# A change to a kernel

A Trainium2 kernel in raw Bass for eight cores. Each change is traced through the code before it is run; then its result is given, and at the end why.

## The inputs

From the reference program:

~~~python
D_MODEL = 2048
BATCH = 16
SEQ = 256
DEPTH = 1
DEC_BATCH = 2
DEC_SEQ = 1024
GRID_W = 64
N_DIR = 2
A_W = D_MODEL // 2
B_W = D_MODEL - A_W
DK_A = 128
DV_A = 128
H_A = A_W // DV_A
DV_B = 256
DK_B = DV_B // 2
H_B = B_W // DV_B
CONV_W = 3
CHUNK = 64
FFN = 4 * D_MODEL
EPS = 1e-6
SPLIT_SIZES = (3 * A_W, A_W, N_DIR * H_A, N_DIR * H_A,
               H_B * DK_B, H_B * DK_B, B_W, B_W, N_DIR * H_B, N_DIR * H_B)
PROJ_W = sum(SPLIT_SIZES)
def setup_inputs(seed: int = 0) -> dict:
    key = jax.random.key(seed)
    ks = jax.random.split(key, 32)
    nrm = jax.random.normal
    d = D_MODEL
    dt = jnp.exp(jax.random.uniform(ks[17], (DEPTH, N_DIR, H_A), minval=np.log(1e-3), maxval=np.log(1e-1)))
    return {
        'x_prompt': nrm(ks[0], (BATCH, SEQ, d), jnp.float32),
        'x_sample': nrm(ks[1], (DEC_BATCH, DEC_SEQ, d), jnp.float32),
        'state_delta': 0.05 * nrm(ks[2], (DEC_BATCH, DEPTH, N_DIR, H_A, DK_A, DV_A), jnp.float32),
        'state_mlstm_C': 0.1 * nrm(ks[3], (DEC_BATCH, DEPTH, N_DIR, H_B, DK_B, DV_B), jnp.float32),
        'state_mlstm_n': 0.1 * nrm(ks[4], (DEC_BATCH, DEPTH, N_DIR, H_B, DK_B), jnp.float32),
        'state_mlstm_m': 0.5 * nrm(ks[5], (DEC_BATCH, DEPTH, N_DIR, H_B), jnp.float32),
        'c': nrm(ks[6], (DEC_BATCH, d), jnp.float32),
        'c_ctx': nrm(ks[7], (d,), jnp.float32),
        'w_ada': 0.5 * d ** -0.5 * nrm(ks[8], (DEPTH, d, 6 * d), jnp.float32),
        'b_ada': 0.01 * nrm(ks[9], (DEPTH, 6 * d), jnp.float32),
        'norm_mix_pre': 1.0 + 0.05 * nrm(ks[10], (DEPTH, d), jnp.float32),
        'norm_mix_post': 1.0 + 0.05 * nrm(ks[11], (DEPTH, d), jnp.float32),
        'norm_ffn_pre': 1.0 + 0.05 * nrm(ks[12], (DEPTH, d), jnp.float32),
        'norm_ffn_post': 1.0 + 0.05 * nrm(ks[13], (DEPTH, d), jnp.float32),
        'w_in': d ** -0.5 * nrm(ks[14], (DEPTH, d, PROJ_W), jnp.float32),
        'conv_w': CONV_W ** -0.5 * nrm(ks[15], (DEPTH, 3 * A_W, CONV_W), jnp.float32),
        'a_log': jnp.log(jax.random.uniform(ks[16], (DEPTH, N_DIR, H_A), minval=1.0, maxval=16.0)),
        'dt_bias': dt + jnp.log(-jnp.expm1(-dt)),
        'norm_a': 1.0 + 0.05 * nrm(ks[18], (DEPTH, DV_A), jnp.float32),
        'mlstm_ibias': -1.0 + 0.1 * nrm(ks[19], (DEPTH, N_DIR, H_B), jnp.float32),
        'mlstm_fbias': jax.random.uniform(ks[20], (DEPTH, N_DIR, H_B), minval=3.0, maxval=6.0),
        'norm_b': 1.0 + 0.05 * nrm(ks[21], (DEPTH, DV_B), jnp.float32),
        'w_out': d ** -0.5 * nrm(ks[22], (DEPTH, d, d), jnp.float32),
        'w_ffn1': d ** -0.5 * nrm(ks[23], (DEPTH, d, FFN), jnp.float32),
        'w_ffn2': FFN ** -0.5 * nrm(ks[24], (DEPTH, FFN, d), jnp.float32),
    }
~~~

## The kernel

This version passes the check below. Parts that the changes do not touch are left out, as marked.

~~~python
import numpy as np
import concourse.bass as bass
import concourse.mybir as mybir
from concourse.bass_utils import run_bass_kernel_spmd
F32 = mybir.dt.float32
BF16 = mybir.dt.bfloat16
F32R = mybir.dt.float32r
AF = mybir.ActivationFunctionType
ALU = mybir.AluOpType
AX = mybir.AxisListType
D = 2048
KC = 16
NT = 1280
NE = 512
NO = NT - NE
NTILE = NT // 128
HOFF, HLEN = [0, 512], [512, 256]
FFN = 8192
EPS = 1e-6
BIG = 30000.0
NCORES = 8
NR = 5
QSC = float(128 ** -0.5)
NA = 64
NU = 96
CNAMES = ['ident', 'trif', 'trib', 'onesl', 'onesr', 'maskf', 'maskb', 'm01f', 'm01b']
P_COND, P_BADA, P_NRM, P_CW, P_NAB, P_FLG, P_GP, P_SM, P_MR, NPRM = 0, 32, 128, 192, 264, 267, 269, 317, 325, 328
LANE = [[0, 1, 2, 3, 4, 5, 6, 7], [8, 9, 7, 6, 5, 4, 9, 8]]
# ... lines 29 to 50 left out
def parts(kind):
    return [(512, 1024), (1024, 1280)] if kind in ('q', 'g', 'bq', 'bo0', 'bo1') else [(0, 512), (512, 1024), (1024, 1280)]
def in_row(kinds, h):
    g, at = [], 0
    for kind in kinds:
        for p, (c0, c1) in enumerate(parts(kind)):
            g.append((at // 8, at % 8, 'f%d' % (len(g) % 2), (kind, h, p)))
            at += (c1 - c0) // 128
    return g
# ... lines 60 to 81 left out
def count_fill():
    n = {'f0': 0, 'f1': 0, 'f2': 0}
    pos, bank = {}, {}
    for it in range(-1, 13):
        for s, u, b, g in fill_of(it):
            pos[g] = n[b]
            bank[g] = b
            n[b] += 1
    return pos, bank
FPOS, FBANK = count_fill()
ADA1 = 32
COL = {'q': (0, 1), 'k': (8, 1), 'v': (16, 1), 'g': (24, 1), 'bq': (32, 1), 'bk': (36, 1),
       'bv0': (40, 2), 'bv1': (41, 2), 'bo0': (48, 2), 'bo1': (49, 2)}
def steps_of(g):
    c0, c1 = parts(g[0])[g[2]]
    return (c1 - c0) // 128
def ends():
    e = {}
    for it in range(-1, 11):
        for s, u, b, g in fill_of(it):
            if g[0] in COL:
                at = 8 * (8 * it + s) + u + steps_of(g)
                e.setdefault((at // 8, at % 8), []).append(g)
    return e
ENDED = ends()
def last_uses():
    w = [('out', c, 0, (0,)) for c in range(16)] + [('out', c, 0, (1,)) for c in range(16)]
    w += [('w1', c, 0, (0,)) for c in range(8)]
    for c in range(8, 32):
        w.append(('w1', c, 0, (0, 1)))
        if c % 3 == 1:
            w.append(('w1', c // 3 - 3, 0, (1,)))
    w += [('w2', c, q, (0, 1)) for c in range(16) for q in (1, 0)]
    w += [('w1', c, 0, (0, 1)) for c in range(32, 64)]
    w += [('w2', c, q, (0, 1)) for c in range(14) for q in (2, 3)]
    return w + [('w2', c, q, (p,)) for p in (0, 1) for c in (14, 15) for q in (2, 3)]
LUSE = last_uses()
# ... lines 119 to 137 left out
WL = weight_order()
WI = {k: i for i, (k, at) in enumerate(WL)}
# ... lines 140 to 157 left out
WDONE = used_up()
def build():
    nc = bass.Bass("TRN2", target_bir_lowering=False)
    cat, offs = make_consts()
    NCF = cat.shape[1]
    def din(name, shape):
        return nc.dram_tensor(name, list(shape), F32, kind="ExternalInput").ap()
    def dout(name, shape):
        return nc.dram_tensor(name, list(shape), F32, kind="ExternalOutput").ap()
# ... lines 167 to 177 left out
    st_m = dout("st_m", [8, 5])
    scr_t = nc.dram_tensor("scr_fm", [32, NT], F32)
    scr = scr_t.ap()
    SEMS = {}
    def sem(name):
        if name not in SEMS:
            SEMS[name] = nc.alloc_semaphore(name=name)
        return SEMS[name]
    def sb(name, shape, dtype):
        return nc.alloc_sbuf_tensor(name, list(shape), dtype)
    scopes = []
    def sbs(name, shape, dtype):
        g = nc.sbuf_tensor(name, list(shape), dtype)
        h = g.__enter__()
        scopes[-1].append(g)
        return h
    def close_scope():
        for g in reversed(scopes.pop()):
            g.__exit__(None, None, None)
    PR = sb("prmt", [128, NPRM], F32)
    ONESB = sb("onesb", [128, 128], BF16)
    IDB = sb("identb", [128, 128], BF16)
    EPSC = sb("epsc", [128, 2], F32)
    WB = [sb("wb%d" % i, [128, 16, 128], BF16) for i in range(NR)]
# ... lines 202 to 209 left out
    CF = sbs("cf", [128, NCF], F32)
    hT = sbs("hT", [128, KC, NT], BF16)
    NFL = sbs("nfl", [128, 1], F32)
    CWF = sbs("cwf", [128, 2, 24], F32)
    EM0 = sbs("em0", [128, 8], F32)
    EMF = sbs("emf", [128, 40], F32)
    negA = sbs("negA", [128, 16], F32)
    EG = sbs("eg", [128, NTILE, 2, 24], F32)
    DS = sbs("ds", [128, NTILE, 104], F32)
    OSS = sbs("oss", [128, 6], F32)
    JNK = sbs("jnk", [128, 2, 256], BF16)
    scopes.append([])
    X = sbs("x", [128, KC, NT], F32)
    SQX = [sbs("sqx%d" % i, [128, NT], BF16) for i in range(2)]
    RVX = sbs("rvx", [128, NT], F32)
    close_scope()
    scopes.append([])
    GR = [sbs("graw%d" % i, [128, NO], BF16) for i in range(3)]
    OO = [sbs("oo%d" % i, [128, 6, 128], F32) for i in range(2)]
    OS = sbs("osum", [128, 6, 128], F32)
    STG = [sbs("stg%d" % i, [128, 2, 128], F32) for i in range(2)]
    CIN = [sbs("cin%d" % i, [128, 2, 257], F32) for i in range(2)]
    scopes.append([])
    RAW = [sbs("raw%d" % i, [128, NT], F32) for i in range(2)]
    Y3 = [sbs("ycv%d" % i, [128, NT], F32) for i in range(3)]
    VSB = sbs("vsb", [128, NT], BF16)
    QN = [sbs("qn0", [128, NO], BF16), None]
    KN = [sbs("kn0", [128, NT], BF16), None]
    scopes.append([])
    TZ = sbs("tz", [128, NTILE, 40], F32)
    TG = sbs("tg", [128, NTILE, 40], F32)
    GL = sbs("gl", [128, NTILE, 24], F32)
    LI = sbs("li", [128, NTILE, 8], F32)
    LBT = sbs("lbt", [128, NTILE, 2, 8], F32)
    CS = sbs("cs", [128, NTILE, 24], F32)
    TOT = sbs("tot", [128, NTILE, 2, 24], F32)
    TRX = sbs("trx", [128, NTILE, 72], F32)
    FM = sbs("fm", [32, NT], F32)
    LFT = sbs("lft", [8, NT], F32)
    LIT = sbs("lit", [8, NT], F32)
    CUM = sbs("cum", [8, NT], F32)
    VMX = sbs("vmx", [8, NT], F32)
    ONE8 = sbs("one8", [8, 256], F32)
    MX4 = sbs("mx4", [8, 5], F32)
    MF = sbs("mf", [8, 5], F32)
    EMS = sbs("ems", [8, 5], F32)
    XD = sbs("xd", [8, 8, 5], F32)
    sbs("behind_x", [128, 1280], F32)
    GW = sbs("gw", [128, KC, 48], BF16)
    close_scope()
    SA = [sbs("sa%d" % d, [128, 128], F32) for d in range(2)]
    SAb = [sbs("sab%d" % d, [128, 128], BF16) for d in range(2)]
    UU = [sbs("uu%d" % i, [128, 2, 128], F32) for i in range(2)]
    WT = [sbs("wt%d" % i, [128, 2, 128], BF16) for i in range(2)]
    ATT = [sbs("att%d" % i, [128, 2, 128], BF16) for i in range(3)]
    QG = [sbs("qg%d" % i, [128, 2, 128], BF16) for i in range(3)]
    KD = [sbs("kd%d" % i, [128, 2, 128], BF16) for i in range(3)]
    VN = [sbs("vn%d" % d, [128, 128], BF16) for d in range(2)]
    BC = [sbs("bc%d" % i, [128, 2, 2, 128], F32) for i in range(2)]
    GE = [sbs("ge%d" % i, [128, 2, 4, 128], F32) for i in range(2)]
    KQ = sbs("kkqk", [128, 2, 2, 128], F32)
    MLR = [sbs("mlr%d" % i, [128, 3, 2, 128], F32) for i in range(2)]
    CQP = [sbs("cqp%d" % i, [128, 2, 2, 128], F32) for i in range(2)]
    CHR = [sbs("chr%d" % i, [128, 2, 128], F32) for i in range(2)]
    TTB = sbs("ttb", [128, 2, 128], BF16)
    KBG = [sbs("kbg%d" % i, [128, 2, 128], BF16) for i in range(2)]
    VB = [sbs("vbt%d" % i, [128, 2, 128], BF16) for i in range(2)]
    SD = [sbs("sd%d" % i, [128, 2, 128], F32) for i in range(2)]
    QN[1] = sbs("qn1", [128, NO], BF16)
    KN[1] = sbs("kn1", [128, NT], BF16)
    KT = [sbs("kt%d" % i, [128, NTILE, 128], BF16) for i in range(2)]
    VT = [sbs("vt%d" % i, [128, NTILE, 128], BF16) for i in range(2)]
    close_scope()
    scopes.append([])
    QB = [None, None]
    KBB = [None, None]
    OG = [None, None]
    KTB = [None, None]
    VE = [None, None]
    KBF = sbs("kbf", [128, NT], F32)
    VBR = sbs("vbr", [128, 2, NT], BF16)
    for i in range(2):
        if i == 1:
            HB = [sbs("hb%d" % j, [128, 6, 256], F32) for j in range(2)]
# ... lines 294 to 298 left out
    HS = sbs("hs", [128, 6, 256], F32)
    DW = [sbs("dw%d" % i, [128, 2, 128], BF16) for i in range(2)]
    KP = [sbs("kp%d" % i, [128, 2, 128], BF16) for i in range(2)]
    TM = [sbs("tm%d" % d, [128, 2], F32) for d in range(2)]
    CN = [sbs("cn%d" % d, [128, 257], F32) for d in range(2)]
    CNb = [sbs("cnb%d" % d, [128, 264], BF16) for d in range(2)]
    STGB = [sbs("stgb%d" % i, [128, 2, 257], F32) for i in range(2)]
# ... lines 306 to 310 left out
    FT = sbs("ft", [128, KC, NO], F32)
    RTB = sbs("rtb", [128, 32, NO], BF16)
    RV = [sbs("rv%d" % p, [128, HLEN[p]], F32) for p in range(2)]
    SQT = [sbs("sqt%d" % i, [128, 512], BF16) for i in range(2)]
    RL = [sbs("rl%d" % i, [128, 512], F32) for i in range(2)]
    RLH = [sbs("rlh%d" % i, [128, 512], F32) for i in range(2)]
    close_scope()
    H2 = yT
    PS = {n: nc.alloc_psum_tensor("ps_" + n, [128, 512], F32)
          for n in ('f0', 'f1', 'f2', 'k', 'i', 'j', 's0', 's1')}
    PSD = [PS['s0'], PS['s1']]
    PDC = [PS['i'], PS['j']]
    def cf(name):
        o, n = offs[name]
        return CF[:, o:o + n]
    def par(c0, n=1):
        return PR[:, c0:c0 + n]
    def wb(i):
        return WB[i % NR]
    def rvt(h):
        return RAW[3 * h % 2]
    def sqb(h):
        return RAW[(3 * h + 1) % 2][:].bitcast(BF16)
    def par2(c0, n):
        return PR[:, c0:c0 + n].unsqueeze(2).to_broadcast([128, n, 2])
    def pcol(c0, c1, k):
        return PR[:, c0:c1].unsqueeze(1).to_broadcast([128, k, c1 - c0])
    def tiles(m):
        return (LANE[0][m % 8], LANE[1][m % 8])
    def dirs(m):
        return (0, 0 if m % 8 < 2 else 1)
    def lanes_out(m):
        return (1,) if m % 8 < 4 else (0, 1)
    def outs(d, c):
        return c if d == 1 else 8 * (c // 16) + max(0, c % 16 - 8)
    def own(t, k=1):
        return slice((t - 4) * 128, (t - 4 + k) * 128)
    def opart(p):
        return slice(HOFF[p], HOFF[p] + HLEN[p])
    def evacuated(e, g):
        e.wait_ge(sem(FBANK[g] + '_fr'), FPOS[g] + 1)
    MO = [offs['maskf'][0], offs['maskb'][0]]
    MASKS = CF[:, MO[0]:MO[0] + 768].rearrange("p (d m n) -> p d m n", d=2, m=3)
    GPS = PS['s0'][:, 0:480].rearrange("p (t n) -> p t n", t=NTILE)
    GTR = ['i', 'j', 'f2']
    ADAB = ['k', 's0', 's1', 'f2']
    def sp_first(e):
        e.dma_start(PR[:], prm).then_inc(sem('prm'), 16)
        for q in range(4):
            e.dma_start(X[:, 4 * q:4 * q + 4, :], xT[512 * q:512 * q + 512, :].rearrange("(k p) n -> p k n", p=128)
                        ).then_inc(sem('x%d' % q), 16)
        e.dma_start(CF[:], cst).then_inc(sem('cst'), 16)
    def pool_first(e):
        e.memset(ONESB[:], 1.0)
        e.memset(EPSC[:, 0:1], EPS)
        e.memset(EPSC[:, 1:2], 1.0).then_inc(sem('cons'), 1)
        for i in range(ADA1 + NR):
            if i >= NR:
                e.wait_ge(sem(WDONE[i - NR][0]), WDONE[i - NR][1])
            (kind, c), at = WL[i]
            e.dma_start(wb(i)[:].rearrange("p k n -> p (k n)"), wsrc[kind][c]).then_inc(sem('w%d' % (i % NR)), 16)
            if i == 24:
                e.dma_start(GW[:].rearrange("p k n -> p (k n)"), w_gate).then_inc(sem('gw'), 16)
# ... lines 374 to 421 left out
    def dve_first(e):
# ... lines 423 to 432 left out
        e.wait_ge(sem('cst'), 16)
        e.tensor_copy(IDB[:], cf('ident')).then_inc(sem('idb'), 1)
        e.wait_ge(sem('nega'), 1)
        e.tensor_scalar(negA[:], negA[:], -1.0, None, ALU.mult).then_inc(sem('nega2'), 1)
# ... lines 437 to 453 left out
    def sp_gates(e):
        e.wait_ge(sem('fm'), 3)
        e.dma_start(scr, FM[:]).then_inc(sem('scr'), 16)
        e.wait_ge(sem('mf'), 1)
        e.dma_start(st_m, MF[:]).then_inc(sem('st_m'), 16)
    def pe_gates(e, n, u):
        if (n, u) == (-8, 5):
# ... lines 461 to 479 left out
    def act_gates(e, n, u):
# ... lines 481 to 484 left out
        if (n, u) == (-7, 2):
            e.wait_ge(sem('g_tr'), 1)
            e.activation(FM[:, 0:512], PS['i'][0:32, :], AF.Copy).then_inc(sem('fm'), 1)
            e.activation(FM[:, 512:1024], PS['j'][0:32, :], AF.Copy).then_inc(sem('fm'), 1)
            e.activation(FM[:, 1024:1280], PS['f2'][0:32, 0:256], AF.Copy).then_inc(sem('fm'), 1)
            e.wait_ge(sem('ds'), 1)
            e.activation(EG[:].rearrange("p t c n -> p (t c n)"), TOT[:].rearrange("p t c n -> p (t c n)"), AF.Exp)
# ... lines 492 to 494 left out
            e.activation(DS[:, :, 64:88], DS[:, :, 64:88], AF.Exp)
            e.activation(DS[:, :, 96:104], DS[:, :, 96:104], AF.Exp).then_inc(sem('dse'), 1)
        if (n, u) == (-6, 2):
            e.wait_ge(sem('mf'), 1)
            e.activation(EMS[:], MF[:], AF.Exp, scale=-1.0).then_inc(sem('ems'), 1)
    def dve_gates(e, n, u):
        if (n, u) == (-8, 0):
# ... lines 502 to 509 left out
            e.scalar_tensor_tensor(TZ[:, :, 32:40], GPS[:, :, 40:48], -1.0, pcol(P_GP + 40, P_GP + 48, NTILE),
                                   ALU.mult, ALU.subtract).then_inc(sem('tz'), 1)
        if (n, u) == (-8, 3):
            e.wait_ge(sem('tg'), 3)
# ... lines 514 to 519 left out
        if (n, u) == (-8, 6):
# ... lines 521 to 541 left out
            e.tensor_tensor(DS[:, :, 16:32], CS[:, :, 0:16], LBT[:].rearrange("p t d n -> p t (d n)"), ALU.add)
            e.tensor_tensor(DS[:, :, 80:88], LI[:], CS[:, :, 16:24], ALU.subtract).then_inc(sem('ds0'), 1)
            e.wait_ge(sem('ds0'), 1)
            e.wait_ge(sem('cs'), 2)
# ... lines 546 to 576 left out
        if (n, u) == (-6, 4):
            e.wait_ge(sem('ems'), 1)
            for q in range(5):
                ins = e.tensor_scalar(XD[:, :, q], CF[0:8, offs['ident'][0]:offs['ident'][0] + 8], EMS[:, q:q + 1], None, ALU.mult)
            ins.then_inc(sem('xd'), 1)
        if (n, u) == (-5, 4):
            e.wait_ge(sem('g_em'), 1)
            e.tensor_copy(EMF[:], PS['k'][:, 0:40]).then_inc(sem('emf'), 1)
    SLOTS = range(-8, 102)
    WAT = {}
    for i in range(ADA1 + NR, len(WL)):
        WAT.setdefault(WL[i - NR][1], []).append(i)
    SILU = {(3, 4): ('k', 0), (3, 5): ('q', 0), (3, 6): ('g', 0), (3, 7): ('v', 0), (4, 0): ('g', 1)}
    CWI = [1, 0, 2]
    CONV = {(1, 3): (0, 0), (1, 4): (0, 1), (1, 5): (0, 2), (2, 1): (1, 0), (2, 2): (1, 1), (2, 3): (1, 2),
            (3, 3): (2, 0), (3, 4): (2, 1), (3, 5): (2, 2)}
    FILL = {}
# ... lines 594 to 596 left out
    def sp_mix(e):
        sp_gates(e)
        e.wait_ge(sem('scr'), 16)
        e.wait_ge(sem('dse'), 1)
        for n in SLOTS:
            m = n + 1
            if 0 <= m < NA:
                h = m // 8
                if m >= 2:
                    e.wait_ge(sem('ga'), m - 1)
                    e.wait_ge(sem('geb'), m - 1)
                for d in range(2):
                    src = bass.AP(scr_t, (16 * dirs(m)[d] + 8 + h) * NT + tiles(m)[d] * 128, [[0, 128], [-8 * NT, 2], [1, 128]])
                    e.dma_start(BC[m % 2][:, d], src).then_inc(sem('bc%d' % (m % 2)), 16)
            if -4 <= n < 60 and n % 8 == 4:
                h = n // 8 + 1
                if h >= 2:
                    for d in range(2):
                        e.wait_ge(sem('sd%d' % d), 16 * (h - 2) + 2 + 4 * d)
                e.dma_start(SD[h % 2][:], sdelta[:, h].rearrange("d p n -> p d n")).then_inc(sem('sdl%d' % (h % 2)), 16)
            if 60 <= n < 92 and n % 8 == 4:
                b = n // 8 - 7
                if b >= 2:
# ... lines 620 to 635 left out
    def pool_mix(e):
        for n in SLOTS:
            it, s = n // 8, n % 8
            h = it + 1
            for u in range(8):
# ... lines 641 to 647 left out
                    e.wait_ge(sem('slu'), 3 * h + 2)
                    e.tensor_tensor(sqb(h)[:, 0:NO], Y3[1][:, NE:NT], Y3[1][:, NE:NT], ALU.mult).then_inc(sem('sq'), 1)
                if 0 <= n < NA and u == 3:
                    p = n % 2
                    if n >= 2:
                        e.wait_ge(sem('j_ev'), 6 * (n - 2) + 1)
                    e.wait_ge(sem('kq_sb'), n + 1)
                    e.wait_ge(sem('gea'), n + 1)
                    e.tensor_tensor(MLR[p][:, 0].bitcast(F32R), KQ[:, 0], GE[p][:, :, 0, :], ALU.mult).then_inc(sem('m'), 1)
                    e.tensor_tensor(MLR[p][:, 1].bitcast(F32R), KQ[:, 0], GE[p][:, :, 1, :], ALU.mult)
                    idb = cf('ident').unsqueeze(1).to_broadcast([128, 2, 128])
                    e.tensor_tensor(MLR[p][:, 2].bitcast(F32R), idb, MLR[p][:, 0], ALU.subtract
                                    )._wait_ge(sem('m'), n + 1).then_inc(sem('mlr'), 1)
                if 0 <= n < NA and u == 5:
                    hh, ts = n // 8, tiles(n)
                    if n >= 3:
                        e.wait_ge(sem('kv0'), 2 * (n - 2))
                        e.wait_ge(sem('kv1'), 2 * (n - 2))
                    e.wait_ge(sem('geb'), n + 1)
                    e.wait_ge(sem('qn'), hh + 1)
                    for d in lanes_out(n):
                        ins = e.tensor_tensor(QG[n % 3][:, d, :], QN[hh % 2][:, own(ts[d])], GE[n % 2][:, d, 3, :], ALU.mult)
                    ins.then_inc(sem('qg'), 1)
# ... lines 671 to 763 left out
    def pe_mix(e):
        e.wait_ge(sem('idb'), 1)
        e.wait_ge(sem('mod1'), 4)
        for n in SLOTS:
            if n == -2:
                e.wait_ge(sem('emf'), 1)
                e.wait_ge(sem('dse'), 1)
                e.wait_ge(sem('scr'), 16)
                e.wait_ge(sem('st_m'), 16)
            for u in range(8):
                pe_gates(e, n, u)
                m, ci = n - 2, u // 4
                if 0 <= m < NA and u % 4 == 0:
                    c = 2 * m + ci
                    if ci == 0:
                        e.wait_ge(sem('j_ev'), 6 * m + 6)
                    for d in range(2):
                        e.wait_ge(sem('sd%d' % d), c + 1)
                        e.matmul(PSD[d][:, 0:128], WT[m % 2][:, d, :], SAb[d][:], start=True, stop=True
                                 ).then_inc(sem('ws%d' % d), 1)
                if 0 <= m < NA and u % 4 == 2:
                    c = 2 * m + ci
                    if ci == 0:
                        e.wait_ge(sem('qg'), m + 1)
                        e.wait_ge(sem('ak'), m + 1)
                    for d in range(2):
                        ch = ci if dirs(m)[d] == 0 else 1 - ci
# ... lines 791 to 816 left out
                                 ).then_inc(sem('dc%d' % d), 1)
                m, k = n - 1, u + 1
                if 0 <= m < NA and k <= 6:
                    p = m % 2
                    if k == 1:
                        e.wait_ge(sem('mlr'), m + 1)
                        if m >= 1:
                            e.wait_ge(sem('i_ev'), 6 * m)
                        P, Q = MLR[p][:, 0], MLR[p][:, 1]
                    else:
                        e.wait_ge(sem('i_ev'), 6 * m + k - 1)
                        P, Q = CQP[(k - 1) % 2][:, 1], CQP[(k - 1) % 2][:, 0]
                    R = MLR[p][:, 2] if k == 2 else CHR[(k - 1) % 2][:]
# ... lines 830 to 839 left out
                    if k >= 2:
                        if k > 2 or m >= 1:
                            e.wait_ge(sem('j_ev'), 6 * m + k - 2)
                        for d in range(2):
                            ins = e.matmul(PS['j'][:, d * 128:d * 128 + 128], Q[:, d, :].bitcast(F32R), R[:, d, :].bitcast(F32R),
                                           start=True, stop=True)
                        ins.then_inc(sem('j_mm'), 1)
                if 0 <= m < NA and k == 7:
                    p = m % 2
                    e.wait_ge(sem('kbv'), m + 1)
                    e.wait_ge(sem('i_ev'), 6 * m + 5)
                    e.wait_ge(sem('j_ev'), 6 * m + 5)
                    for d in range(2):
                        ins = e.matmul(PS['i'][:, d * 128:d * 128 + 128], TTB[:, d, :], VB[p][:, d, :], start=True, stop=True)
                    ins.then_inc(sem('i_mm'), 1)
                    for d in range(2):
                        ins = e.matmul(PS['j'][:, d * 128:d * 128 + 128], KBG[p][:, d, :], TTB[:, d, :], start=True, stop=True)
                    ins.then_inc(sem('j_mm'), 1)
                if 0 <= n < NA and u == 1:
                    h, ts = n // 8, tiles(n)
                    if n >= 1:
                        e.wait_ge(sem('kq_sb'), n)
                    e.wait_ge(sem('kn'), h + 1)
                    e.wait_ge(sem('qn'), h + 1)
                    for d in range(2):
                        tk = slice(ts[d] * 128, ts[d] * 128 + 128)
                        ins = e.matmul(PS['k'][:, d * 128:d * 128 + 128], KN[h % 2][:, tk], KN[h % 2][:, tk], start=True, stop=True)
                    for d in lanes_out(n):
                        tk = slice(ts[d] * 128, ts[d] * 128 + 128)
                        ins = e.matmul(PS['k'][:, 256 + d * 128:384 + d * 128], KN[h % 2][:, tk], QN[h % 2][:, own(ts[d])],
                                       start=True, stop=True)
                    ins.then_inc(sem('kq_ps'), 1)
                m = n - 1
                if NA <= m < NU and u == 1:
                    b, ts = m // 8 - 8, tiles(m)
                    if m == NA:
                        e.wait_ge(sem('kq_sb'), NA)
                    else:
                        e.wait_ge(sem('dw'), m - NA)
                    e.wait_ge(sem('kbb'), b + 1)
                    evacuated(e, ('bq', b, 0))
                    evacuated(e, ('bq', b, 1))
                    for d in lanes_out(m):
                        tk = slice(ts[d] * 128, ts[d] * 128 + 128)
                        ins = e.matmul(PS['k'][:, d * 128:d * 128 + 128], KBB[b % 2][:, tk], QB[b % 2][:, own(ts[d])], start=True, stop=True)
                    ins.then_inc(sem('kq_ps'), 1)
                pe_fill(e, n, u)
    def act_mix(e):
        def evac_wait(g):
            e.wait_ge(sem(FBANK[g] + '_ps'), FPOS[g] + 1)
        for n in SLOTS:
# ... lines 891 to 893 left out
            for u in range(8):
# ... lines 895 to 906 left out
                if 0 <= n < NA:
                    p, hh, ts = n % 2, n // 8, tiles(n)
                    if u == 1:
                        e.wait_ge(sem('ga'), n + 1)
                        for d in range(2):
                            cl = dirs(n)[d] * 8 + hh
                            e.activation(GE[p][:, d, 0, :], GE[p][:, d, 0, :], AF.Exp, bias=DS[:, ts[d], cl:cl + 1])
                            ins = e.activation(GE[p][:, d, 1, :], GE[p][:, d, 1, :], AF.Exp, bias=DS[:, ts[d], 16 + cl:17 + cl], scale=-1.0)
                        ins.then_inc(sem('gea'), 1)
                    if u == 2:
                        if n >= 1:
                            e.wait_ge(sem('mlr'), n)
                            e.wait_ge(sem('ak'), n)
                        if len(lanes_out(n)) == 2:
                            e.activation(KQ[:].rearrange("p a d n -> p (a d n)"), PS['k'][:], AF.Copy
                                         )._wait_ge(sem('kq_ps'), n + 1).then_inc(sem('kq_sb'), 1)
                        else:
                            e.wait_ge(sem('kq_ps'), n + 1)
                            e.activation(KQ[:, 0].rearrange("p d n -> p (d n)"), PS['k'][:, 0:256], AF.Copy)
                            e.activation(KQ[:, 1, 1, :], PS['k'][:, 384:512], AF.Copy).then_inc(sem('kq_sb'), 1)
                    if u == 3:
                        if n >= 2:
                            e.wait_ge(sem('qg'), n - 1)
                        d0 = lanes_out(n)[0]
                        e.activation(GE[p][:, d0:2, 3, :], BC[p][:, d0:2, 1, :], AF.Exp)
                        for d in lanes_out(n):
                            cl = dirs(n)[d] * 8 + hh
                            ins = e.activation(GE[p][:, d, 2, :], GE[p][:, d, 2, :], AF.Exp, bias=DS[:, ts[d], cl:cl + 1])
# ... lines 935 to 970 left out
                for g in ENDED.get((n, u), []):
# ... lines 972 to 974 left out
                    if kind in ('k', 'q', 'v'):
# ... lines 976 to 982 left out
                        evac_wait(g)
                        e.activation(RAW[j % 2][:, c0:c1], ps[:, 0:c1 - c0], AF.Copy).then_inc(sem(FBANK[g] + '_fr'), 1)
                if h <= 7 and (s, u) in ((1, 2), (2, 0), (3, 2)):
                    i = s - 1
# ... lines 987 to 995 left out
                    cw = P_CW + 24 + CWI[i] * 8 + h
                    e.activation(Y3[i][:, c0:NT], RAW[(3 * h + i) % 2][:, c0:NT], AF.Copy, scale=PR[:, cw:cw + 1]).then_inc(sem('ctr'), 1)
                if h <= 7 and (s, u) in SILU:
                    kind, p = SILU[(s, u)]
# ... lines 1000 to 1029 left out
                if h <= 7 and (s, u) in ((6, 2), (6, 3)):
# ... lines 1031 to 1034 left out
                    e.activation(VT[h % 2][:, 5 * (u - 2):5 * (u - 2) + 5, :].rearrange("p t n -> p (t n)"),
                                 PS[FBANK[g]][:].bitcast(BF16)[:, 0:640], AF.Copy).then_inc(sem(FBANK[g] + '_fr'), 1)
                if 1 <= it <= 8 and s == 2 and u in (1, 3):
                    if u == 1:
# ... lines 1039 to 1047 left out
                for g in ENDED.get((n, u), []):
# ... lines 1049 to 1052 left out
                    if kind in ('bv0', 'bv1'):
                        evac_wait(g)
                        if gb >= 1 and kind == 'bv0' and p == 0:
                            for i in range(4):
                                e.wait_ge(sem(FBANK[('btv', gb - 1, i)] + '_ps'), FPOS[('btv', gb - 1, i)] + 1)
                        e.activation(VBR[:, int(kind[2]), c0:c1], ps, AF.Copy).then_inc(fr, 1)
                    elif kind == 'bq':
                        evac_wait(g)
                        if gb >= 2:
                            e.wait_ge(sem('nd0'), 8 * (gb - 1))
                            e.wait_ge(sem('nd1'), 16 * (gb - 1))
                        e.activation(QB[gb % 2][:, opart(p)], ps, AF.Copy, scale=QSC).then_inc(fr, 1)
                    elif kind in ('bo0', 'bo1'):
                        evac_wait(g)
# ... lines 1067 to 1069 left out
                if 0 <= b <= 3:
                    if s == 1 and u == 4:
                        if b >= 2:
                            e.wait_ge(sem('kq_ps'), NA + 8 * (b - 1))
                        for p in range(3):
                            evacuated(e, ('bk', b, p))
                        if b == 1:
                            e.wait_ge(sem('qg'), NA)
                        e.activation(KBB[b % 2][:], KBF[:], AF.Copy).then_inc(sem('kbb'), 1)
                    if s == 6 and u == 1:
                        og = OG[b % 2][:].rearrange("p j n -> p (j n)")
# ... lines 1081 to 1106 left out
    def dve_mix(e):
        def evac_wait(g):
            e.wait_ge(sem(FBANK[g] + '_ps'), FPOS[g] + 1)
        for n in SLOTS:
            it, s = n // 8, n % 8
            h, b = it + 1, it - 7
            for u in range(8):
                dve_gates(e, n, u)
                if (n, u) == (0, 0):
                    e.wait_ge(sem('sdl0'), 16)
                    e.tensor_copy(SAb[0][:], SD[0][:, 0, :]).then_inc(sem('sd0'), 1)
# ... lines 1118 to 1218 left out
                if 0 <= m < NA and k <= 6:
                    if k >= 2:
                        e.wait_ge(sem('j_mm'), 6 * m + k - 1)
                        ps = PS['j'][:, 0:256].rearrange("p (d n) -> p d n", d=2)
                        R = MLR[m % 2][:, 2] if k == 2 else CHR[(k - 1) % 2][:]
                        dst = CHR[k % 2][:].bitcast(F32R) if k <= 5 else TTB[:]
                        e.tensor_tensor(dst, R, ps, ALU.add).then_inc(sem('j_ev'), 1)
                if 0 <= m < NA and k == 7:
                    if m >= 2:
                        e.wait_ge(sem('ws0'), 2 * (m - 2) + 2)
                        e.wait_ge(sem('ws1'), 2 * (m - 2) + 2)
                    e.tensor_copy(WT[m % 2][:], PS['j'][:, 0:256].rearrange("p (d n) -> p d n", d=2)
                                  )._wait_ge(sem('j_mm'), 6 * m + 6).then_inc(sem('j_ev'), 1)
                if 0 <= n < NA:
                    p, hh, ts = n % 2, n // 8, tiles(n)
                    if u == 0:
                        if n >= 2:
                            e.wait_ge(sem('mlr'), n - 1)
                            e.wait_ge(sem('ak'), n - 1)
                        e.wait_ge(sem('bc%d' % p), 32 * (n // 2 + 1))
                        mk = MASKS if n % 8 >= 2 else MASKS[:, 0].unsqueeze(1).to_broadcast([128, 2, 3, 128])
                        e.tensor_tensor(GE[p][:, :, 0, :], BC[p][:, :, 0, :], mk[:, :, 0, :], ALU.add)
                        e.tensor_tensor(GE[p][:, :, 1:3, :], BC[p][:, :, 1, :].unsqueeze(2).to_broadcast([128, 2, 2, 128]),
                                        mk[:, :, 1:3, :], ALU.add).then_inc(sem('ga'), 1)
                    if u == 4:
                        for i in range(2):
                            evacuated(e, ('tk', hh, i))
                        if n >= 3:
                            e.wait_ge(sem('kv0'), 2 * (n - 2))
                            e.wait_ge(sem('kv1'), 2 * (n - 2))
                        for d in range(2):
                            cl = 64 + dirs(n)[d] * 8 + hh
                            e.tensor_scalar(KD[n % 3][:, d, :], KT[hh % 2][:, ts[d], :], DS[:, ts[d], cl:cl + 1], None, ALU.mult)
                        e.wait_ge(sem('kq_sb'), n + 1)
                        d0 = lanes_out(n)[0]
                        e.tensor_tensor(ATT[n % 3][:, d0:2, :], KQ[:, 1, d0:2, :], GE[p][:, d0:2, 2, :], ALU.mult
                                        )._wait_ge(sem('geb'), n + 1).then_inc(sem('ak'), 1)
                m = n - 1
                if NA <= m < NU and u == 2:
                    bb, ts = m // 8 - 8, tiles(m)
                    if m >= NA + 2:
                        if outs(0, 2 * (m - NA - 2) + 2) >= 1:
                            e.wait_ge(sem('nd0'), outs(0, 2 * (m - NA - 2) + 2))
                        e.wait_ge(sem('nd1'), 2 * (m - NA - 2) + 2)
                    e.wait_ge(sem('kq_ps'), m + 1)
                    for d in lanes_out(m):
                        cl = 80 + dirs(m)[d] * 4 + bb
# ... lines 1266 to 1293 left out
                if h <= 7 and s == 5 and u == 4:
                    if h >= 2:
                        e.wait_ge(sem('kq_ps'), 8 * (h - 1))
                    e.tensor_tensor(KN[h % 2][:], Y3[0][:], rvt(h)[:], ALU.mult)._wait_ge(sem('rv'), 2 * h + 1).then_inc(sem('kn'), 1)
                if h <= 7 and (s, u) in ((6, 5), (6, 6)):
# ... lines 1299 to 1377 left out
    BK = ['f0', 'f1', 'f2', 's0', 's1']
    GRP = {}
    LASTN = {}
# ... lines 1381 to 1391 left out
    RTN = {x: i + 1 for i, x in enumerate(W1SEQ)}
    def need_rt(c0, p):
        return max(RTN[(c, p)] for c in range(c0, c0 + 16))
    def sp_ffn(e):
# ... lines 1396 to 1405 left out
        e.wait_ge(sem('ys'), 512)
        e.wait_ge(sem('st_m'), 16)
        e.wait_ge(sem('std0'), 512)
        e.wait_ge(sem('std1'), 512)
        e.wait_ge(sem('stc0'), 256)
        e.wait_ge(sem('stc1'), 256)
    def pool_ffn(e):
        for i in WAT[(10 ** 6, 0)]:
            e.wait_ge(sem(WDONE[i - NR][0]), WDONE[i - NR][1])
            key = WL[i][0]
            e.dma_start(wb(i)[:].rearrange("p k n -> p (k n)"), wsrc[key[0]][key[1]]).then_inc(sem('w%d' % (i % NR)), 16)
    def pe_ffn(e):
        sq = [0]
        def norm_part(bank, c, p):
            e.wait_ge(sem('sqf'), sq[0] + 1)
            e.matmul(PS[bank][:, 0:HLEN[p]], ONESB[:], SQT[sq[0] % 2][:, 0:HLEN[p]], start=c == 0, stop=c == 15).then_inc(sem('pn'), 1)
            sq[0] += 1
# ... lines 1423 to 1476 left out
    FNORM = {}
# ... lines 1478 to 1482 left out
        def square(src, p, s1, v1):
            if sq[0] >= 2:
                e.wait_ge(sem('pn'), sq[0] - 1)
            e.activation(SQT[sq[0] % 2][:, 0:HLEN[p]], src, AF.Square)._wait_ge(s1, v1).then_inc(sem('sqf'), 1)
            sq[0] += 1
        rms_n = [0]
        def rms(bank, p):
            rms_n[0] += 1
            e.wait_ge(sem('pn'), sq[0])
            e.activation(RV[p][:], PS[bank][:, 0:HLEN[p]], AF.Ln, scale=1.0 / D, bias=EPSC[:, 0:1]).then_inc(sem('rvd'), 1)
            e.activation(RV[p][:], RV[p][:], AF.Exp, scale=-0.5)._wait_ge(sem('rvd'), rms_n[0]).then_inc(sem('rvf'), 1)
        def h2(c, p):
            e.activation(H2[:, c, opart(p)], RLH[c % 2][:, 0:HLEN[p]], AF.Identity, scale=a2[:, c, p:p + 1], bias=modT[:, 48 + c, p:p + 1]
                         )._wait_ge(sem('rlx'), 16 * p + c + 1).then_inc(sem('h2'), 1)
        def out_square(c, p):
            j, before = GRP[('out', c, 0, p)]
            square(FT[:, c, opart(p)], p, sem('e%d' % j), before + 1)
# ... lines 1500 to 1535 left out
        def bank(g):
            return PS[BK[GRP[g][0]]][:, 0:HLEN[g[3]]]
        def evac(c, p):
            g = ('out', c, 0, p)
            e.tensor_copy(FT[:, c, opart(p)], bank(g))._wait_ge(sem('w_done'), LASTN[g]).then_inc(sem('e%d' % GRP[g][0]), 1)
        def x1_part(c, p):
            e.tensor_tensor(FT[:, c, opart(p)], FT[:, c, opart(p)], RV[p][:], ALU.mult).then_inc(sem('mixn'), 1)
            e.scalar_tensor_tensor(X1[:, c, opart(p)], FT[:, c, opart(p)], g1p[:, c, p:p + 1], X1[:, c, opart(p)], ALU.mult, ALU.add
                                   )._wait_ge(sem('mixn'), 16 * p + c + 1).then_inc(sem('x1d'), 1)
        def h2_part(c, p):
            if p + c >= 2:
                e.wait_ge(sem('h2'), 16 * p + c - 1)
            e.tensor_tensor(RLH[c % 2][:, 0:HLEN[p]], X1[:, c, opart(p)], RV[p][:], ALU.mult).then_inc(sem('rlx'), 1)
        def squares(n1):
            c, p = W1SEQ[n1]
            j, before = GRP[('w1', c, 0, p)]
            e.wait_ge(sem('e%d' % j), before + 1)
            r = RL[n1 % 2][:, 0:HLEN[p]]
            e.tensor_tensor(RTB[:, c % 32, opart(p)], r, r, ALU.mult).then_inc(sem('rt'), 1)
        def w2_evac(c, hs, p):
            g = ('w2', c, hs, p)
            dst = FT[:, c, opart(p)]
            e.wait_ge(sem('w_done'), LASTN[g])
            if hs == 0:
                e.tensor_copy(dst, bank(g)).then_inc(sem('e%d' % GRP[g][0]), 1)
            else:
                e.tensor_tensor(dst, dst, bank(g), ALU.add).then_inc(sem('e%d' % GRP[g][0]), 1)
        def last_part(c, p):
            e.tensor_tensor(FT[:, c, opart(p)], FT[:, c, opart(p)], RV[p][:], ALU.mult).then_inc(sem('ftn'), 1)
            e.scalar_tensor_tensor(FT[:, c, opart(p)], FT[:, c, opart(p)], g2p[:, c, p:p + 1], X1[:, c, opart(p)], ALU.mult, ALU.add
                                   )._wait_ge(sem('ftn'), 16 * p + c + 1).then_inc(sem('ft'), 1)
# ... lines 1567 to 1612 left out
        def _(e):
            sp_first(e)
            sp_mix(e)
            sp_ffn(e)
        @block.scalar
        def _(e):
            act_first(e)
            act_mix(e)
            act_ffn(e)
        @block.vector
        def _(e):
            dve_first(e)
            dve_mix(e)
            dve_ffn(e)
        @block.gpsimd
        def _(e):
            pool_first(e)
            pool_mix(e)
            pool_ffn(e)
        @block.tensor
        def _(e):
            pe_first(e)
            pe_mix(e)
            pe_ffn(e)
    return nc
PROMPT_SEQS = [[0], [1], [2], [3], [4, 5, 6], [7, 8, 9], [10, 11, 12], [13, 14, 15]]
def backwards(core):
    return core in (0, 2)
def turn(v, n):
    return np.concatenate([v[..., n:2 * n], v[..., 0:n]], axis=-1)
def pack(w):
    n = w.shape[1] // 128
    return np.ascontiguousarray(w.reshape(KC, 128, n, 128).transpose(2, 1, 0, 3)).reshape(n, 128, 2048)
def cols(v):
    return v.reshape(-1, 128).T
# ... lines 1648 to 1680 left out
    for core in range(NCORES):
# ... lines 1682 to 1708 left out
_CACHE = {}
# ... lines 1710 to 1725 left out
    for core in range(NCORES):
# ... lines 1727 to 1744 left out
~~~

## The check

Each version is built for the chip and then run in the instruction-level simulator with its race detector on. The run must end, and the outputs must be finite and agree with the reference within bounds. A version can fail by a data race, a semaphore race, a deadlock, NaN or inf, wrong values, a read of memory that it has not written, or a refusal by the build. The simulator fills memory that was never written with NaN and refuses most reads of bytes that still belong to an earlier tile. The race detector takes semaphore waits and drains, with what follows from them, as order. Queue order serves between TensorE's matmuls and transposes, except in the row-tile case below; on another engine it does not order a compute instruction's write after an earlier compute instruction's read, whatever the distance. It also counts as data races, when nothing orders them, two engines on one PSUM bank and 32-partition quadrant, reads included; two matmuls from different row tiles of one tiling mode into one bank and quadrant; and two Pool instructions in which different Q7 cores both read or both write the same 16 partitions, the cores being counted from each operand's start partition. A wait on an engine's compute instruction covers its earlier compute instructions. Most reads of SBUF or PSUM bytes last written under another tensor's name are refused, padding included.

## Change 1, to the kernel above

~~~diff
--- before.py
+++ after.py
@@ -267,7 +267,6 @@
     VN = [sbs("vn%d" % d, [128, 128], BF16) for d in range(2)]
     BC = [sbs("bc%d" % i, [128, 2, 2, 128], F32) for i in range(2)]
     GE = [sbs("ge%d" % i, [128, 2, 4, 128], F32) for i in range(2)]
-    KQ = sbs("kkqk", [128, 2, 2, 128], F32)
     MLR = [sbs("mlr%d" % i, [128, 3, 2, 128], F32) for i in range(2)]
     CQP = [sbs("cqp%d" % i, [128, 2, 2, 128], F32) for i in range(2)]
     CHR = [sbs("chr%d" % i, [128, 2, 128], F32) for i in range(2)]
@@ -351,6 +350,7 @@
         e.wait_ge(sem(FBANK[g] + '_fr'), FPOS[g] + 1)
     MO = [offs['maskf'][0], offs['maskb'][0]]
     MASKS = CF[:, MO[0]:MO[0] + 768].rearrange("p (d m n) -> p d m n", d=2, m=3)
+    PKQ = PS['k'][:].rearrange("p (a d n) -> p a d n", a=2, d=2)
     GPS = PS['s0'][:, 0:480].rearrange("p (t n) -> p t n", t=NTILE)
     GTR = ['i', 'j', 'f2']
     ADAB = ['k', 's0', 's1', 'f2']
@@ -608,8 +608,12 @@
                 for d in range(2):
                     src = bass.AP(scr_t, (16 * dirs(m)[d] + 8 + h) * NT + tiles(m)[d] * 128, [[0, 128], [-8 * NT, 2], [1, 128]])
                     e.dma_start(BC[m % 2][:, d], src).then_inc(sem('bc%d' % (m % 2)), 16)
-            if -4 <= n < 60 and n % 8 == 4:
+            if n == -2 or (0 <= n < 60 and n % 8 == 4):
                 h = n // 8 + 1
+                if h == 0:
+                    e.wait_ge(sem('st_m'), 16)
+                    e.wait_ge(sem('emf'), 1)
+                    e.wait_ge(sem('dse'), 1)
                 if h >= 2:
                     for d in range(2):
                         e.wait_ge(sem('sd%d' % d), 16 * (h - 2) + 2 + 4 * d)
@@ -651,13 +655,9 @@
                     p = n % 2
                     if n >= 2:
                         e.wait_ge(sem('j_ev'), 6 * (n - 2) + 1)
-                    e.wait_ge(sem('kq_sb'), n + 1)
-                    e.wait_ge(sem('gea'), n + 1)
-                    e.tensor_tensor(MLR[p][:, 0].bitcast(F32R), KQ[:, 0], GE[p][:, :, 0, :], ALU.mult).then_inc(sem('m'), 1)
-                    e.tensor_tensor(MLR[p][:, 1].bitcast(F32R), KQ[:, 0], GE[p][:, :, 1, :], ALU.mult)
+                    e.wait_ge(sem('m'), n + 1)
                     idb = cf('ident').unsqueeze(1).to_broadcast([128, 2, 128])
-                    e.tensor_tensor(MLR[p][:, 2].bitcast(F32R), idb, MLR[p][:, 0], ALU.subtract
-                                    )._wait_ge(sem('m'), n + 1).then_inc(sem('mlr'), 1)
+                    e.tensor_tensor(MLR[p][:, 2].bitcast(F32R), idb, MLR[p][:, 0], ALU.subtract).then_inc(sem('mlr'), 1)
                 if 0 <= n < NA and u == 5:
                     hh, ts = n // 8, tiles(n)
                     if n >= 3:
@@ -820,6 +820,7 @@
                     p = m % 2
                     if k == 1:
                         e.wait_ge(sem('mlr'), m + 1)
+                        e.wait_ge(sem('lm'), m + 1)
                         if m >= 1:
                             e.wait_ge(sem('i_ev'), 6 * m)
                         P, Q = MLR[p][:, 0], MLR[p][:, 1]
@@ -858,7 +859,8 @@
                 if 0 <= n < NA and u == 1:
                     h, ts = n // 8, tiles(n)
                     if n >= 1:
-                        e.wait_ge(sem('kq_sb'), n)
+                        e.wait_ge(sem('ak'), n)
+                        e.wait_ge(sem('lm'), n)
                     e.wait_ge(sem('kn'), h + 1)
                     e.wait_ge(sem('qn'), h + 1)
                     for d in range(2):
@@ -873,7 +875,7 @@
                 if NA <= m < NU and u == 1:
                     b, ts = m // 8 - 8, tiles(m)
                     if m == NA:
-                        e.wait_ge(sem('kq_sb'), NA)
+                        e.wait_ge(sem('ak'), NA)
                     else:
                         e.wait_ge(sem('dw'), m - NA)
                     e.wait_ge(sem('kbb'), b + 1)
@@ -913,17 +915,6 @@
                             e.activation(GE[p][:, d, 0, :], GE[p][:, d, 0, :], AF.Exp, bias=DS[:, ts[d], cl:cl + 1])
                             ins = e.activation(GE[p][:, d, 1, :], GE[p][:, d, 1, :], AF.Exp, bias=DS[:, ts[d], 16 + cl:17 + cl], scale=-1.0)
                         ins.then_inc(sem('gea'), 1)
-                    if u == 2:
-                        if n >= 1:
-                            e.wait_ge(sem('mlr'), n)
-                            e.wait_ge(sem('ak'), n)
-                        if len(lanes_out(n)) == 2:
-                            e.activation(KQ[:].rearrange("p a d n -> p (a d n)"), PS['k'][:], AF.Copy
-                                         )._wait_ge(sem('kq_ps'), n + 1).then_inc(sem('kq_sb'), 1)
-                        else:
-                            e.wait_ge(sem('kq_ps'), n + 1)
-                            e.activation(KQ[:, 0].rearrange("p d n -> p (d n)"), PS['k'][:, 0:256], AF.Copy)
-                            e.activation(KQ[:, 1, 1, :], PS['k'][:, 384:512], AF.Copy).then_inc(sem('kq_sb'), 1)
                     if u == 3:
                         if n >= 2:
                             e.wait_ge(sem('qg'), n - 1)
@@ -1240,6 +1231,14 @@
                         e.tensor_tensor(GE[p][:, :, 0, :], BC[p][:, :, 0, :], mk[:, :, 0, :], ALU.add)
                         e.tensor_tensor(GE[p][:, :, 1:3, :], BC[p][:, :, 1, :].unsqueeze(2).to_broadcast([128, 2, 2, 128]),
                                         mk[:, :, 1:3, :], ALU.add).then_inc(sem('ga'), 1)
+                    if u == 2:
+                        if n >= 2:
+                            e.wait_ge(sem('j_ev'), 6 * (n - 2) + 1)
+                            e.wait_ge(sem('mlr'), n - 1)
+                        e.wait_ge(sem('gea'), n + 1)
+                        e.wait_ge(sem('kq_ps'), n + 1)
+                        e.tensor_tensor(MLR[p][:, 0].bitcast(F32R), PKQ[:, 0], GE[p][:, :, 0, :], ALU.mult).then_inc(sem('m'), 1)
+                        e.tensor_tensor(MLR[p][:, 1].bitcast(F32R), PKQ[:, 0], GE[p][:, :, 1, :], ALU.mult).then_inc(sem('lm'), 1)
                     if u == 4:
                         for i in range(2):
                             evacuated(e, ('tk', hh, i))
@@ -1249,9 +1248,8 @@
                         for d in range(2):
                             cl = 64 + dirs(n)[d] * 8 + hh
                             e.tensor_scalar(KD[n % 3][:, d, :], KT[hh % 2][:, ts[d], :], DS[:, ts[d], cl:cl + 1], None, ALU.mult)
-                        e.wait_ge(sem('kq_sb'), n + 1)
                         d0 = lanes_out(n)[0]
-                        e.tensor_tensor(ATT[n % 3][:, d0:2, :], KQ[:, 1, d0:2, :], GE[p][:, d0:2, 2, :], ALU.mult
+                        e.tensor_tensor(ATT[n % 3][:, d0:2, :], PKQ[:, 1, d0:2, :], GE[p][:, d0:2, 2, :], ALU.mult
                                         )._wait_ge(sem('geb'), n + 1).then_inc(sem('ak'), 1)
                 m = n - 1
                 if NA <= m < NU and u == 2:
~~~

### Trace

1. The diff, hunk by hunk.
 - `KQ` (2048 bytes per partition) goes. Tiles allocated after it in that scope sit 2048 bytes lower.
 - `PKQ` becomes a view of bank `PS['k']`.
 - SP: the first `SD` load moves from n = -4 to n = -2, behind `st_m`, `emf`, `dse`.
 - Pool u == 3 keeps only the `MLR[p][:, 2]` subtraction and waits on `m`.
 - PE: k == 1 also waits `lm`; the u == 1 bank rewrite waits `ak` and `lm`; m == NA waits `ak`.
 - ACT: the copy at u == 2 goes, with its `mlr` and `ak` waits.
 - DVE: u == 2 gains two products incrementing `m` and `lm`; `ATT` reads `PKQ` without the `kq_sb` wait.

2. Addresses, measured from the base where `TZ` and later `SA` start; small tile padding is ignored. Gate scope: `TRX` ends at 10880, `FM` 16000, `LFT` 21120, `LIT` 26240, `CUM` 31360, `VMX` 36480, `ONE8` 37504; `MX4`, `MF`, `EMS`, `XD` follow to about 37760, `behind_x` to about 42880, `GW` to about 44416. Delta scope: `GE` ends at 22016. Now `MLR` is 22016 to 28160, `CQP` to 32256, `CHR` to 34304, `TTB` to 34816, `KBG` to 35840, `VB` to 36864, `SD` to 38912, `QN[1]` to 40448, `KN[1]` to 43008, and `KT` starts there.

3. Does the early `SD[0]` load overwrite live gate tiles? It covers 36864 to 37888: `ONE8`, `MX4`, `MF`, `EMS`, `XD`. Before, it lay inside the idle `behind_x`. `st_m >= 16` covers the DMA reading `MF`. `emf >= 1` comes from DVE's copy behind `g_em`, hence behind PE's use of `XD`, DVE's `XD` writes, and the `ems` activation that read `MF`. Earlier DVE work on `ONE8` and `MX4` precedes it on DVE, and a wait covers earlier instructions. The three waits therefore close the new overlap.

4. Load index and liveness: -2 // 8 + 1 = 0, so n = -2 loads h = 0; n = 4 loads h = 1, n = 52 loads h = 7. The eight loads remain, so `sdl` counts agree. SP issued `st_m` in `sp_gates`, before this wait. `emf` is raised at DVE (-5, 4), whereas DVE first needs `sdl0` at (0, 0). No cycle appears.

5. Does `KT[0]`, now over part of `GW`, meet a live read? `KT` holds evacuated PE transposes of K. PE reads `GW` for the gate projections first, and the evacuation awaits later PE work. The evacuation text is left out, but the `tk` bank protocol necessarily follows the transposes. `KN[1]` overlaps `GW`'s first bytes only at h = 1, much later.

6. Can the first DVE products at n = 0 hit live `LFT`, `LIT` or `CUM` bytes? `e.wait_ge(sem('kq_ps'), n + 1)` follows PE's waits at n = -2 on `emf`, `dse`, `scr` and `st_m`. These carry the gate work along. Pool then writes `MLR[0][:, 2]` after `m >= 1`, and inherits this order.

7. Rewriting `MLR`: n = 2 waits `j_ev >= 1` and `mlr >= 1`; n = 33 waits 187 and 32; n = 63 waits 367 and 62. `j_ev` gains six per tile (k = 2 to 7), so 6(n-2)+1 is the k = 2 addition for tile n-2. That addition waited on PE's k = 2 product, after PE's k = 1 reads, and itself read `MLR[2]`. `mlr` covers Pool's read of `MLR[0]`. All three classes of reader are ordered.

8. Is `GE` rewritten under the second DVE product? At n = 2, u = 0, `mlr >= 1` implies only `m >= 1`, not `lm >= 1`, and DVE queue order would not serve for a write after a read. However, the same block waits `ak >= n - 1`, which is 1: the `ATT` instruction of slot 0 comes after its `lm` product, so that wait covers it. ACT's in-place exponentials wait on `ga`, and `qg` still guards slice 3 against Pool.

9. Bank `k`: at n = 1 PE waits `ak >= 1` and `lm >= 1`; at n = 63 both are 63; at m = NA it waits `ak >= 64`. `ak` follows both products on DVE and marks the final bank read itself. On the read side, `kq_ps >= n + 1` precedes the first product and hence `ATT`. ACT no longer reads the bank. PE and DVE alternate; the Trainium skill's PSUM page says access must be kept apart by bank and quadrant, and these waits do so.

10. Lanes: for n = 0 to 3, `lanes_out` is `(1,)`, so columns 256:384 are not rewritten. `d0 = 1` makes `ATT` read 384:512 only. The `MLR` products read 0:256, both directions written. No stale column is consumed.

11. Operand legality: each product has one PSUM input and one SBUF input, with an SBUF output. The PSUM page permits at most one PSUM tensor input for VectorE. The float32r output form is already used by DVE on `CHR`. Pool no longer reads `KQ` and never touches PSUM.

12. Liveness in slot n: DVE u = 0 raises `ga`; ACT u = 1 raises `gea`; PE u = 1 needs slot n-1 `ak` and `lm`, besides `kn` and `qn`, then raises `kq_ps`. DVE u = 2 first handles k = 3 of tile n-1, whose PE work needs no slot-n `lm`, then makes both products. Pool u = 3 follows `m`. Next-slot PE k = 1 waits `mlr` and `lm` at n. At n = 63 both reach 64. `m` and `lm` each have one incrementing engine.

13. Did ACT lose an order through the removed `mlr`/`ak` waits? The printed `GE` activations keep `ga` and `qg`; reloading `BC` still waits `ga` and `geb`. The evacuations of bank `i` depend on `i_mm`, which follows DVE's `j_ev` chain through PE. Some ACT text is left out, so any extra dependence there cannot be examined.

14. Later mLSTM tiles share bytes with the lowered `MLR` and `CQP`. `DW`, which lies on `SD` and not on these two, is first written for m = 64 at slot 65 behind `kq_ps >= 65`; PE by then has issued the delta solve reads of tile 63. Initialisation of `CN` and allocation lines are left out, and no conflict is shown.

15. The riskiest new access is the `SD[0]` DMA over `MF` and `XD`; `e.wait_ge(sem('emf'), 1)` together with `st_m` closes it. The `GE` overwrite is closed by `ak`, the bank by `ak` and `lm`. Remaining doubt concerns unseen users of the shifted bytes. The forecast is a pass.

Verdict before the run: it passes the check (chance of passing: 83 in 100).

### Result

The version passed the check. It also gave the right result on a Trainium2 chip.

## Why change 1 passed

A near version failed with a data race:

~~~text
RaceCondition: Single-core race (core 0)
READ(ems) without proper synchronization with prior op WRITE(sd0) that updates sdl0 to 16, but this READ only waited on sdl0 >= 0. The prior op is SDMA packets on HWDGE queue of SP (qSPDynamicHW) engines 0,1,2,3,4,5,6,7,8,9,10,11,12,13,14,15 (#8 on engine 0).
Prior Instruction I-60 :  SP DMACopy out=[dt.float32@sd0_set:[[256, 128], [128, 2], [1, 128]]] in=[dt.float32@sdelta_set:[[128, 128], [131072, 2], [1, 128]]] queue=qSPDynamicHW mode=Copy oob_is_err=True cce_op=AluOpType.bypass single_packet=False ant_dge_precooked=True  update:S[sdl0]+=16
[cut]
~~~

From that version to this one:

~~~diff
--- before.py
+++ after.py
@@ -613,5 +613,6 @@
                 if h == 0:
                     e.wait_ge(sem('st_m'), 16)
-                    e.wait_ge(sem('ems'), 1)
+                    e.wait_ge(sem('emf'), 1)
+                    e.wait_ge(sem('dse'), 1)
                 if h >= 2:
                     for d in range(2):
~~~

The rule comes from the message: a DMA's write into bytes that another tensor's reader on a compute engine still uses needs a semaphore wait or a drain from which the reader's completion follows. Dropping `KQ`, 2048 bytes per partition, lowers `SD[0]` from 38912..39936, inside `behind_x`, to 36864..37888 (padding ignored). It then covers part of `ONE8` and all of `MX4`, `MF`, `EMS` and `XD`.

The near version waited on `ems`. ACT raises that when `EMS` has been written, before its reader runs: DVE at (-6, 4) waits `e.wait_ge(sem('ems'), 1)` and only then reads `EMS[:, q:q + 1]` into `XD`. The load could therefore overwrite `EMS` under that read. The message names `READ(ems)` against `WRITE(sd0)`, instruction I-60. The message does not show the reading instruction; the `XD` product is the only reader of `EMS` in the printed code.

This version has `e.wait_ge(sem('emf'), 1)`. `emf` is raised by DVE's copy at (-5, 4), later on the queue that reads `EMS`, and a wait covers that engine's earlier instructions. The copy follows `g_em`, which likely follows PE's read of `XD`; that PE text is left out. `st_m` covers the DMA that reads `MF`. This version also adds a `dse` wait, but SP has already waited for `dse` at the top of `sp_mix` in both versions, so the `emf` wait makes the difference; a version with `emf` alone was not run.

The bank is kept right separately by PE's `ak` and `lm` waits.

The trace in hindsight. The forecast was right. Step 3 decided it: it placed `SD[0]` over `EMS` and `XD` and closed the overlap with `emf` and `st_m`, which is where the near version broke.

The recounts hold: `SD` at 36864, eight loads, `j_ev` waits 1, 187 and 367, `mlr` 1, 32 and 62, and 65 for `kq_ps`.

Steps 3 and 5 rested on left-out PE gate and `tk` lines, step 13 on left-out ACT text, and step 14 on left-out allocations. The pass settles those doubts for the checker. The chip run showed the right result.

To carry over. When removing a buffer shifts later tiles onto an earlier scope's tiles, list the last readers and writers of each newly covered tile, on each engine and by each DMA, and put the first write behind semaphore waits or drains from which the completion of all of them follows. A semaphore that only marks the old tile as written is not enough.
